# Two-layer modulated transformer trunk with windowed, differential and dense attention

A Trainium2 kernel in Tile, and a series of changes to it. Each change is traced through the code, then its result is given.

The kernel runs 512 sample and 128 prompt tokens through an even and an odd layer, keeping activations feature-major in 16 tiles that are split into a high and a low float32r part, so that each projection takes three matmuls per weight block. `run_tiles` streams weights and accumulates each output column outside `trans` in two PSUM halves of 320 tokens, while `run_pairs` computes pairs of columns from precombined forms. Attention and normalisation are Python generators in the lists `prep` and `attn`, which `slot` advances between quarters of a projection, except that a run with `mid` advances `attn` inside the quarters. Rows that do not stay in SBUF pass through DRAM tiles such as `ydram`, `vdram` and `xdram`. The framework derives all waits from the traced reads and writes, and a new tile of a tag waits until the slot's earlier tile has been released.

## The kernel

This version passes the check below. Parts that the changes do not touch are left out, as marked.

~~~python
import math
from contextlib import ExitStack
import ml_dtypes
import numpy as np
import concourse.bass as bass
import concourse.tile as tile
from concourse import mybir
from concourse._compat import with_exitstack
F32 = mybir.dt.float32
F32R = mybir.dt.float32r
BF16 = mybir.dt.bfloat16
AF = mybir.ActivationFunctionType
ALU = mybir.AluOpType
AX = mybir.AxisListType
PSUM = bass.MemoryType.PSUM
DRAM = bass.MemoryType.DRAM
P = 128
D = 2048
KT = D // P
NS = 512
NP = 128
NT = NS + NP
HALF = NT // 2
CTX = 256
EPS = 1e-6
DONE = object()
LAM_INIT = 0.8 - 0.6 * math.exp(-0.3 * 1)
SCALE = P ** -0.5
SPLIT = slice(NS, NT)
EV = {n: o for n, o in zip(("q", "k", "v", "g", "u", "b", "c", "h"),
                           (0, 1024, 1280, 1536, 2560, 3584, 4608, 5632))}
OD = {n: o for n, o in zip(("cq", "ck", "cv", "cg", "dq", "dk", "dv", "dg"),
                           (0, 1024, 2048, 3072, 4096, 5120, 5376, 5632))}
P_BUFS = 4
W_BUFS = 4
TRANS = [0, 1, 4, 5, 6, 7]
GRACE = 3
RAW_AHEAD = 5
SPLIT_AHEAD = 3
FILL0 = 1.68
@with_exitstack
def trunk_kernel(ctx: ExitStack, tc: tile.TileContext, I: dict, O: dict):
    nc = tc.nc
    V, A, PE, G = nc.vector, nc.scalar, nc.tensor, nc.gpsimd
    const = ctx.enter_context(tc.tile_pool(name="const", bufs=1))
    hpool = ctx.enter_context(tc.tile_pool(name="h", bufs=1))
    wpool = ctx.enter_context(tc.tile_pool(name="w", bufs=W_BUFS))
    small = ctx.enter_context(tc.tile_pool(name="small", bufs=4))
    dram = ctx.enter_context(tc.tile_pool(name="scratch", bufs=1, space=DRAM))
    pproj = ctx.enter_context(tc.tile_pool(name="pproj", bufs=1, space=PSUM))
    pS = ctx.enter_context(tc.tile_pool(name="pS", bufs=1, space=PSUM))
    pT = ctx.enter_context(tc.tile_pool(name="pT", bufs=2, space=PSUM))
    def psT():
        return pT.tile([P, 512], F32, tag="T", name="T")
# ... lines 55 to 57 left out
    def open_pool(name):
        pools[name] = tc.tile_pool(name=name, bufs=1, reuse_waits="tile")
        pools["cur"] = pools[name].__enter__()
    def close(name):
        pools.pop(name).__exit__(None, None, None)
    SIZE = {"xr": (NT, 3), "w8": (KT // 2 * P, 4), "sx": (KT // 2 * P, 1), "sf": (KT // 2 * P, 1)}
    def lay_out(tags):
        for tag in tags.split():
            n, bufs = SIZE.get(tag, (6 * HALF, 1))
            pools["cur"].tile([P, n], F32, tag=tag, name=tag, bufs=bufs)
    ident = const.tile([P, P], F32, name="ident")
    half = const.tile([P, 8], F32, name="half")
    V.memset(half, -0.5)
    sT = const.tile([P, KT, 32], F32, name="sT")
    V.memset(sT, 0.0)
    vec = const.tile([P, 160], F32, name="vec")
    open_pool("start")
    sp = pre = pools["cur"]
    rows_a = wpool.tile([P, P], F32, tag="raw", name="rows_a")
    def x_load(b):
        src = I["x_sample"][0, b * P:(b + 1) * P, :] if b < 4 else I["x_prompt"][0]
        ts = []
        for g in range(2):
            ts.append(hpool.tile([P, 1024], F32, tag=f"h{15 - 2 * b - g}", name="xb"))
# ... lines 82 to 89 left out
    rows_b = wpool.tile([P, P], F32, tag="raw", name="rows_b")
# ... lines 91 to 95 left out
    ada_t = [pre.tile([P, 2048], F32, name=f"ada{i}") for i in range(4)]
    ada_sb = pre.tile([P, 512], F32, name="ada_sb")
    h_t = [pre.tile([P, NT], F32, name=f"ht{i}") for i in range(2)]
    th = wpool.tile([32, P], F32, tag="raw", name="th")
# ... lines 100 to 111 left out
    ones = const.tile([P, 32], F32, name="ones")
    V.memset(ones, 1.0)
    mod = [const.tile([P, 48, 2], F32, name=f"mod{l}") for l in range(2)]
    gsc = [const.tile([P, KT, 2], F32, name=f"gsc{l}") for l in range(2)]
    hgt = [const.tile([P, KT, 2], F32, name=f"hgt{l}") for l in range(2)]
    nhgt = [const.tile([P, KT, 2], F32, name=f"nhgt{l}") for l in range(2)]
# ... lines 118 to 133 left out
    def ada_on_pe(l, cb, h=0, n=4):
# ... lines 135 to 149 left out
        red = small.tile([P, n, 2], F32, tag="red", name="red", bufs=2)
# ... lines 151 to 154 left out
    def ada_on_dve(blocks):
        for l, cb in blocks:
            ap = pools["ada"]
            acc = [ap.tile([P, 1024], F32, tag=f"acc{c}", name=f"acc{c}", bufs=1) for c in range(2)]
            for kt in range(KT):
                w = ap.tile([P, 1024], F32, tag="adaw", name="adaw", bufs=3)
# ... lines 161 to 168 left out
            for b in range(2):
# ... lines 170 to 174 left out
                sb = ap.tile([P, 256], F32, tag="sb", name="ada_sb2", bufs=1)
# ... lines 176 to 184 left out
    def split(hi, lo, x):
        A.activation(hi, x, AF.Copy)
        V.tensor_sub(lo, x, hi)
    hs, ht = {}, {}
    def new_h(k):
        t = hpool.tile([P, 2, NT], F32R, tag=f"h{k}", name=f"h{k}")
        hs[k], ht[k] = (t[:, 0, :], t[:, 1, :]), t
        return hs[k]
    def load_raw(w_ap, col, qd, js=(0, 4)):
        raw = wpool.tile([P, js[1] - js[0], P], F32, tag="raw", name="raw")
# ... lines 195 to 198 left out
    def split_w(raw):
        wh = wpool.tile(raw.shape, F32R, tag="wh", name="wh")
        wl = wpool.tile(raw.shape, F32R, tag="wl", name="wl")
# ... lines 202 to 204 left out
    HV = ((0, slice(0, HALF)), (1, slice(HALF, NT)))
    last_mm = [None]
    def proj_q(pp, part, qd, pos, halves=HV, alone=False, js=(0, 4)):
        wh, wl = part
        for half_i, sl in halves:
            ps = pp[half_i][:, 0:HALF]
            for j in range(*js):
                hi, lo = hs[qd * 4 + j]
                i = j - js[0]
                PE.matmul(ps, wh[:, i, :], hi[:, sl], start=(j == js[0] if alone else (pos == 0 and j == 0)), stop=False)
                PE.matmul(ps, wh[:, i, :], lo[:, sl], start=False, stop=False)
                last_mm[0] = PE.matmul(ps, wl[:, i, :], hi[:, sl], start=False,
                                       stop=(j == js[1] - 1 if alone else (pos == 3 and j == 3)))
    FIFTHS = (7, 13, 19, 26, 32)
    def proj_parts(pp, part, qd):
        wh, wl = part
        n = 8 * qd
        for half_i, sl in HV:
            ps = pp[half_i][:, 0:HALF]
            for j in range(4):
# ... lines 225 to 228 left out
                n += 1
                yield n
    def new_pp(i):
        if i == 2:
            t = pS.tile([P, 1024], F32, tag="S", name="Sp")
            return t[:, 0:512], t[:, 512:1024]
        return tuple(pproj.tile([P, 512], F32, tag=f"p{h}{i}", name=f"p{h}") for h in "ab")
    prep, attn = [], []
    class Task:
        def __init__(self, steps, *tags):
            self.steps, self.tags = steps, tags
        def __next__(self):
            return next(self.steps)
    def release(tag):
        while any(tag in getattr(g, "tags", ()) for g in attn):
            advance(attn, 1)
    def advance(queue, n):
        for g in queue[:n]:
            if next(g, DONE) is DONE:
                queue.remove(g)
    def drain(queue):
        while queue:
            advance(queue, 1)
    credit = [0.0]
    def slot(fill=None, rate=0.0, attend=True):
        advance(prep, len(prep))
        if attend:
            advance(attn, 1)
        credit[0] += rate
        while credit[0] >= 1.0:
            next(fill, None)
            credit[0] -= 1.0
    def run_tiles(jobs, w_ap, make_h, fill=None, rate=0.0, ahead=None, order=(0, 1, 2, 3), before=None,
                  last=None, by_half=False, mid=False, trans=[], grace=0, cut=None, summed=None, led=None, freed=None):
        if trans:
            lp = tc.tile_pool(name="lead", bufs=1, side="right")
            lead_pool = lp.__enter__()
            sums = {n: lead_pool.tile([P, NT], F32, name=f"sum{n}") for n in trans}
            held = [n for n in range(2 + len(trans)) if n not in trans]
            leads = [n for m in range(len(held) + 1) for n in trans[m:m + 1] + held[m:m + 1]]
            leads += trans[len(held) + 1:]
        else:
            leads, held, lp = list(range(min(3, len(jobs)))), [], None
        lead = len(leads)
        pps = {n: (sums[n][:, 0:HALF], sums[n][:, HALF:NT]) if n in trans
               else new_pp(1 + held.index(n) if trans else n) for n in leads}
        units = [(pos, qd, js) for pos, qd in enumerate(order) for js in (cut or [(0, 4)])]
        for ui, (pos, qd, js) in enumerate(units):
            raws = {n: load_raw(w_ap, jobs[n][0], qd, js) for n in leads[:W_BUFS]}
            parts = {n: split_w(raws[n]) for n in raws}
            for hv in [HV[:1], HV[1:]] if by_half and pos == 0 else [HV]:
                for k in range(4 * qd + js[0], 4 * qd + js[1]):
                    make_h(k, hv) if by_half else make_h(k)
                for n in leads:
                    if ahead and n == leads[1] and ui + 1 < len(units):
# ... lines 284 to 311 left out
        def begin(fn, pp):
            g = fn(pp)
            if g is not None:
                prep.append(g)
                advance(prep, 1)
# ... lines 317 to 325 left out
        if lead == len(jobs):
            def go_on():
# ... lines 328 to 330 left out
                slot()
                return pending or prep
            return go_on
        run_ahead(0)
# ... lines 335 to 337 left out
        else:
            n = pending.pop(0)
            begin(jobs[n][1], pps[n])
        for i in range(lead, len(jobs)):
            fn = jobs[i][1]
            pp = new_pp((i - lead) % 2)
            split_last = last is not None and i == len(jobs) - 1
            for qd in range(4):
                if mid:
                    for n in proj_parts(pp, parts[t], qd):
                        if n in FIFTHS:
                            advance(attn, 1)
                else:
                    proj_q(pp, parts[t], qd, qd, HV[:1] if split_last else HV)
                if before and qd == 0:
                    before(i)
                t += 1
                run_ahead(t)
                if pending and not prep:
                    n = pending.pop(0)
                    begin(jobs[n][1], pps[n])
                slot(fill, 0.0 if lp else rate, not mid)
            if split_last:
                first = last(pp, 0)
                next(first)
                for qd in range(4):
                    proj_q(pp, parts[t - 4 + qd], qd, qd, HV[1:])
                    next(first, None)
                for _ in last(pp, 1):
                    pass
# ... lines 368 to 377 left out
    def run_pairs(cols, w_ap, mov, room, begin, out, tail):
        ap = pools["cur"]
        W8 = KT // 2
        def load8(tag, col, k0, bufs):
            t = ap.tile([P, W8, P], F32, tag=tag, name=tag, bufs=bufs)
            nc.sync.dma_start(t, w_ap[k0 * P:(k0 + W8) * P, col:col + P].rearrange("(k p) n -> p k n", p=P))
            return t
        st8 = {}
        def load(p, name):
            if p >= len(cols):
                return
            c0, c1 = cols[p]
            if name == "A22":
                st8[p, name] = [load_raw(w_ap, c1, qd) for qd in (2, 3)]
            else:
                st8[p, name] = load8("w8", c1 if name == "A21" else c0, 8 if name == "A12" else 0, 4)
        def halves(t):
            return [t[:, 0:4, :], t[:, 4:8, :]]
        def operand(p, name):
# ... lines 397 to 399 left out
            if name == "N5":
                x = st8["x"] = ap.tile([P, W8, P], F32, tag="sx", name="sx", bufs=1)
# ... lines 402 to 404 left out
            if name == "P6":
                V.tensor_add(st8["x"], st8["x"], a("A11"))
                f = st8["f"] = ap.tile([P, W8, P], F32, tag="sf", name="sf", bufs=1)
# ... lines 408 to 417 left out
        MOV = {"Q1": "B11", "N5": "T1", "P6": "T2", "Q2": "B21", "P7": "T3", "Q3": "B22", "P4": "T4"}
        BANK = {"N5": "pb0", "Q3": "pb0", "Q2": "pb1"}
# ... lines 420 to 449 left out
        for i, (p, name) in enumerate(seq):
            bank, rows_, new = BANK.get(name, f"pa{(p + 1) % 2}"), mov[MOV[name]], name in ("Q1", "N5", "Q2")
            if new:
                banks[bank] = pproj.tile([P, 512], F32, tag=bank, name="pq")[:, 0:HALF]
# ... lines 454 to 476 left out
    def stage(ap, pp):
        s = ap.tile([P, NT], F32, tag="stg", name="stg", bufs=2)
        for i, sl in HV:
            A.copy(s[:, sl], pp[i][:, 0:HALF])
        return s
    def to_rows(src, sample):
        t = psT()
        for i, b in enumerate(range(4) if sample else (4,)):
            PE.transpose(t[:, i * P:(i + 1) * P], src(b), ident)
        return t if sample else t[:, 0:P]
    def cols_of(t):
        return lambda b: t[:, b * P:(b + 1) * P]
    def gate(ap, pp, dst):
        t = ap.tile([P, NT], F32, tag="stg", name="gt_t", bufs=2)
        for i, sl in HV:
            A.activation(t[:, sl], pp[i][:, 0:HALF], AF.Tanh, scale=0.5)
            V.scalar_tensor_tensor(out=dst[:, sl], in0=t[:, sl], scalar=1.0, in1=pp[i][:, 0:HALF],
                                   op0=ALU.add, op1=ALU.mult)
    def k_gen(ap, pp, tag, src, gain, new_out, then=None, more=0):
        raw = ap.tile([P, 2, P], F32, tag="ctxk", name="ctxk", bufs=1)
        nc.sync.dma_start(raw, src.rearrange("(c p) d -> p c d", p=P))
        x = stage(ap, pp)
        yield
        ss = small.tile([P, 5], F32, tag="ss", name="ss")
        kg = ap.tile([P, 5, P], F32, tag="rp", name="kg", bufs=3)
        junk = ap.tile([P, P], F32, tag="junk", name="junk", bufs=1)
        for sample in (True, False):
            t = to_rows(cols_of(x), sample)
            for i, b in enumerate(range(4) if sample else (4,)):
                A.activation(junk, t[:, i * P:(i + 1) * P], AF.Square, accum_out=ss[:, b:b + 1])
            if sample:
                V.tensor_mul(kg[:, 0:4, :], t.rearrange("p (b f) -> p b f", b=4),
                             gain[:, None, :].to_broadcast([P, 4, P]))
            else:
                V.tensor_mul(kg[:, 4, :], t, gain)
        r = small.tile([P, 5], F32, tag="r", name="r")
        V.tensor_scalar(ss, ss, 1.0 / P, EPS, ALU.mult, ALU.add)
        G.tensor_tensor(r, ss, half[:, 0:5], op=ALU.pow)
        V.tensor_mul(kg, kg, r[:, :, None].to_broadcast([P, 5, P]))
        nc.gpsimd.dma_start(new_out, kg[:, 4, :])
        m1 = ap.tile([P, 4, P], F32, tag="rp", name="m1", bufs=3)
        m2 = ap.tile([P, 4, P], F32, tag="rp", name="m2", bufs=3)
        x = kg[:, 0:4, :].rearrange("p b (a h f) -> p (b a) h f", a=2, h=2)
        y = m1.rearrange("p b (a h f) -> p (b a) h f", a=2, h=2)
        z = m2.rearrange("p b (a h f) -> p (b a) h f", a=2, h=2)
        V.tensor_mul(y, x, cosR[:, :, None, :].to_broadcast([P, 8, 2, 32]))
        V.scalar_tensor_tensor(out=z[:, :, 0, :], in0=x[:, :, 1, :], scalar=-1.0, in1=sinR,
                               op0=ALU.mult, op1=ALU.mult)
        V.tensor_mul(z[:, :, 1, :], x[:, :, 0, :], sinR)
        V.tensor_add(m1, m1, m2)
        for _ in range(2 + more):
            yield
        release(tag)
        hi, lo = (ap.tile([P, 896], F32R, tag=tag + t, name=tag + t) for t in "hl")
        st[tag] = (hi, lo)
        t = psT()
        for c in range(2):
            PE.transpose(t[:, c * P:(c + 1) * P], raw[:, c, :], ident)
        split(hi[:, 0:CTX], lo[:, 0:CTX], t[:, 0:CTX])
        t = to_rows(lambda b: m1[:, b, :], True)
        split(hi[:, CTX:CTX + NS], lo[:, CTX:CTX + NS], t)
        t = to_rows(lambda b: kg[:, b, :], False)
        split(hi[:, CTX + NS:CTX + NT], lo[:, CTX + NS:CTX + NT], t)
        if then:
            prep.append(then())
    def q_gen(ap, pp, tag, gain, then=None, wait=True):
        x = ap.tile([P, NT], F32, tag="stg", name="qx", bufs=2)
        sq = ap.tile([P, NT], F32, tag="stg", name="qsq", bufs=2)
# ... lines 545 to 547 left out
        sw = ap.tile([P, NS], F32, tag="rp", name="qsw", bufs=3)
# ... lines 549 to 551 left out
        m = ap.tile([P, NS], F32, tag="rp", name="qm", bufs=3)
# ... lines 553 to 559 left out
        sb = ap.tile([96, 256], F32, tag="qs", name="qs", bufs=1)
# ... lines 561 to 566 left out
        u = small.tile([P, 6], F32, tag="ss", name="u")
# ... lines 568 to 570 left out
        r6 = small.tile([P, 6], F32, tag="r" + tag, name="r" + tag, bufs=1)
        G.tensor_tensor(r6, u, half[:, 0:6], op=ALU.pow)
        r = [r6[:, c:c + 1] for c in (0, 3, 1, 4, 5)]
        hi, lo = (ap.tile([P, NT], F32R, tag=tag + t, name=tag + t) for t in "hl")
# ... lines 575 to 579 left out
    def ctx_load(ap, src, w):
        raw = ap.tile([P, 2, w], F32, tag="ctxv", name="ctxv", bufs=1)
        nc.sync.dma_start(raw, src.rearrange("(c p) d -> p c d", p=P))
        return raw
    def v_rows(ap, x, hi, lo, cols, new_out):
# ... lines 585 to 587 left out
        vp = ap.tile([P, P], F32, tag="vp", name="vp", bufs=1)
# ... lines 589 to 591 left out
    def v_tiles(ap, w):
        release("v")
        st["v"] = tuple(ap.tile([P, 7, w], F32R, tag=t, name=t) for t in ("vh", "vl"))
        return st["v"]
    def v_gen(ap, pp, src, new_out):
        x = stage(ap, pp)
        yield
# ... lines 599 to 601 left out
    def v_load(i):
        t = pools["cur"].tile([P, NT], F32, tag="vraw", name="vraw", bufs=1)
        nc.sync.dma_start(t, vdram[i])
        return t
    def v_kept(ap, first, raw, idx, new_out, then):
        w = len(idx) * P
        x = first
# ... lines 609 to 617 left out
    def soft(ap, width, s, n, rsc, nsink=None, sink=None):
        nm = small.tile([P, 1], F32, tag="nm", name="nm")
# ... lines 620 to 624 left out
        p = ap.tile([P, width], F32, tag="P", name="p", bufs=P_BUFS)
        l = small.tile([P, 1], F32, tag="l", name="l")
        A.activation(p[:, 0:n], s, AF.Exp, scale=rsc, bias=nm, accum_out=l)
        if sink is not None:
            es = small.tile([P, 1], F32, tag="es", name="es")
            A.activation(es, sink, AF.Exp, bias=nm)
            V.tensor_add(l, l, es)
        rl = small.tile([P, 1], F32, tag="rl", name="rl")
        V.reciprocal(rl, l)
        return p, rl, l
    def pt_group(ap, pieces):
# ... lines 636 to 639 left out
        hi = ap.tile([P, 512], F32R, tag="pth", name="pth", bufs=2)
        lo = ap.tile([P, 512], F32R, tag="ptl", name="ptl", bufs=2)
        split(hi[:, 0:n], lo[:, 0:n], t[:, 0:n])
        return hi, lo
    def scores(q, blk, k, segs, masks=()):
        s = pS.tile([P, 1024], F32, tag="S", name="S")
# ... lines 646 to 655 left out
    PROMPT_SEGS = [(0, CTX + NS - P, 2 * P)]
    DENSE_SEGS = [(128, 0, 384), (512, 384, 384)]
# ... lines 658 to 693 left out
        def score(u, j):
            segs, masks, lo, hi, _ = plan(u)
            q = qs[j]
            s = scores(q, u, k, segs, masks)
            p, rl, _ = soft(ap, width, s[:, lo:hi], hi - lo, q[2][u], *sinks[j])
            A.activation(p[:, 0:hi - lo], p[:, 0:hi - lo], AF.Copy, scale=rl)
            ps.setdefault(u, []).append(p)
# ... lines 701 to 716 left out
    CS = ((0, slice(0, HALF), slice(0, HALF), 0),
          (1, slice(HALF, NS), slice(0, NS - HALF), 0),
          (1, slice(NS, NT), slice(NS - HALF, HALF), 1))
    TOKS = ((slice(0, NS), 0), (SPLIT, 1))
    band = const.tile([P, 3, P], BF16, name="band")
    mask_lo, mask_hi, identb = (band[:, i, :] for i in range(3))
    tables = const.tile([P, 1536], F32, name="tables")
    cosR, sinR = (tables[:, o:o + 256].rearrange("p (b f) -> p b f", f=32) for o in (0, 256))
    cosT, sinT = tables[:, 512:1024], tables[:, 1024:1536]
    gain_rows = const.tile([P, 3, P], F32, name="gain_rows")
    gains = {n: vec[:, 154 + i:155 + i] for i, n in enumerate(("a_q_norm", "c_q_norm", "d_q_norm"))}
    gains.update({n: gain_rows[:, i, :] for i, n in enumerate(("a_k_norm", "c_k_norm", "d_k_norm"))})
    sink = const.tile([P, 8], F32, name="sink")
    nsink = const.tile([P, 8], F32, name="nsink")
    nlam = const.tile([P, 1], F32, name="nlam")
    fill0 = ada_on_dve([(0, 8), (0, 10), (1, 4), (1, 0), (1, 6), (1, 2), (1, 8), (1, 10)])
    ydram = [dram.tile([P, NT], F32, name=f"yd{k}") for k in range(KT)]
    x0dram = [dram.tile([P, 4 * NT + 1], F32, name=f"x0d{g}") for g in range(4)]
    xdram = [dram.tile([P, NT], F32, name=f"xd{k}") for k in range(KT)]
    vdram = [dram.tile([P, NT], F32, name=f"vd{k}") for k in range(10)]
    hdram = [dram.tile([P, 2, HALF], F32R, name=f"hd{k}") for k in range(8)]
    y = [None] * KT
    st = {}
    def save_y(*ks):
        for k in ks:
            nc.gpsimd.dma_start(ydram[k], y[k])
    def y_maker(tags, width, held=()):
        def make(k):
            if k in held:
                drain(attn)
                t = y[k]
            else:
                t = pools["cur"].tile([P, width], F32, tag=tags[k % len(tags)], name="yin", bufs=4 // len(tags))[:, 0:NT]
                nc.sync.dma_start(t, ydram[k])
# ... lines 751 to 753 left out
    xTm = [sp.tile([P, 4 * NT + 1], F32, name=f"xT{g}") for g in range(4)]
    xT = [t[:, 0:4 * NT].rearrange("p (j t) -> p j t", j=4) for t in xTm]
    rx = sp.tile([P, 5], F32, name="rx")
    rows = tables[:, 0:NT]
    def x_block(b, ts):
        s4 = small.tile([P, 2], F32, tag="s4", name="s4")
        for g in range(4):
# ... lines 761 to 766 left out
            if g % 2 == 0:
                junk = pS.tile([P, 1024], F32, tag="S", name="sqj")
                A.activation(junk, ts[g // 2], AF.Square, accum_out=s4[:, g // 2:g // 2 + 1])
        ss = small.tile([P, 1], F32, tag="nm", name="ssx")
# ... lines 771 to 773 left out
    def x_rows(bs):
# ... lines 775 to 777 left out
        A.copy(rows[:, bs[0] * P:(bs[-1] + 1) * P], t[:, 0:len(bs) * P])
    def ada_group(g, js):
        for cb in (4 + g, g):
            ada_on_pe(0, cb, js[0] // 2, js[1] - js[0])
# ... lines 782 to 792 left out
    def h0_maker(k):
# ... lines 794 to 799 left out
        for sl, c in TOKS:
            A.activation(hi[:, sl], t[:, sl], AF.Identity, bias=mod[0][:, k, c:c + 1])
            V.scalar_tensor_tensor(out=lo[:, sl], in0=t[:, sl], scalar=mod[0][:, k, c:c + 1], in1=hi[:, sl],
                                   op0=ALU.add, op1=ALU.subtract)
        if k == KT - 1:
            nc.sync.dma_start(tables, I["k_tables"])
            V.tensor_scalar(nsink, sink, -1.0, None, ALU.mult)
    def keep(ui, n, pp):
        g = {(6, 0): 0, (6, 4): 1, (7, 0): 2, (7, 4): 3}.get((ui, n))
        if g is not None:
            V.tensor_copy(xTm[g][:, 4 * NT:], pp[1][:, 0:1])
            nc.gpsimd.dma_start(x0dram[g], xTm[g])
    def even_start():
        close("start")
        open_pool("even")
    def ada_start():
        pools["ada_"] = tc.tile_pool(name="ada", bufs=1, side="right")
        pools["ada"] = pools["ada_"].__enter__()
    def k_job(tag, src, gain, new_out, *a):
        return lambda pp: k_gen(pools["cur"], pp, tag, src, gains[gain], new_out, *a)
    def v_job(src, new_out, *a):
        return lambda pp: v_gen(pools["cur"], pp, src, new_out, *a)
    def q_job(tag, gain, then=None):
        return lambda pp: q_gen(pools["cur"], pp, tag, gains[gain], then)
    def y_pair(i, bufs=2):
        t = pools["cur"].tile([P, 2, NT], F32, tag="y", name="y", bufs=bufs)
# ... lines 826 to 829 left out
        def f(pp):
            if i - i % 2 not in gated:
                gated[i - i % 2] = y_pair(i - i % 2)
            gate(pools["cur"], pp, y[i])
        return f
    def pair_then(width, kk, i, gated):
        def then():
            t = gated[i] if i in gated else y_pair(i)
            def emit(blk, o):
                d, o = t[:, :, blk * P:(blk + 1) * P], o.rearrange("p (j q) -> p j q", j=2)
                if i in gated:
                    V.tensor_mul(d, o, d)
                else:
                    A.copy(d, o)
            def done():
                if i in gated:
                    save_y(i, i + 1)
            sinks = [(nsink[:, j:j + 1], sink[:, j:j + 1]) for j in (i, i + 1)]
            return Task(pair_gen(pools["cur"], width, st[kk], st["v"], (st["q0"], st["q1"]), True, emit, done, sinks),
                        kk, "v", "q0", "q1")
        return then
    def late_gate_job(i, load=False):
        def f(pp):
            ap = pools["cur"]
            if load:
                y[i] = ap.tile([P, NT], F32, tag="vraw", name="yl", bufs=1)
                nc.sync.dma_start(y[i], ydram[i])
            elif i < 8:
                drain(attn)
            t = ap.tile([P, NT], F32, tag="stg", name="gt_t", bufs=2)
            g = ap.tile([P, NT], F32, tag="rp", name="gg", bufs=3)
            for j, sl in HV:
                A.activation(t[:, sl], pp[j][:, 0:HALF], AF.Tanh, scale=0.5)
                V.scalar_tensor_tensor(out=g[:, sl], in0=t[:, sl], scalar=1.0, in1=pp[j][:, 0:HALF],
                                       op0=ALU.add, op1=ALU.mult)
            V.tensor_mul(y[i], y[i], g)
            save_y(i)
        return f
    def u_job(pp):
        st["u"] = stage(pools["cur"], pp)
    def c_job(i):
        def f(pp):
            ap = pools["cur"]
            z = ap.tile([P, 644], F32, tag="z", name="z", bufs=1)
            for c in (0, 513, 514, 643):
                V.memset(z[:, c:c + 1], 0.0)
            u = st["u"]
            V.tensor_mul(z[:, 1:1 + HALF], pp[0][:, 0:HALF], u[:, 0:HALF])
            V.tensor_mul(z[:, 1 + HALF:1 + NS], pp[1][:, 0:NS - HALF], u[:, HALF:NS])
            V.tensor_mul(z[:, 515:643], pp[1][:, NS - HALF:HALF], u[:, SPLIT])
            t = ap.tile([P, 642], F32, tag="rp", name="cv", bufs=3)
            V.tensor_scalar(t, z[:, 0:642], conv_w[:, 0, i:i + 1], None, ALU.mult)
            for j in (1, 2):
                V.scalar_tensor_tensor(out=t, in0=z[:, j:j + 642], scalar=conv_w[:, j, i:i + 1], in1=t,
                                       op0=ALU.mult, op1=ALU.add)
            st["cv"] = t
        return f
    def b_job(i):
        def f(pp):
            if i % 2 == 0:
                y_pair(8 + i)
            t, d = st["cv"], y[8 + i]
            V.tensor_mul(d[:, 0:HALF], pp[0][:, 0:HALF], t[:, 0:HALF])
            V.tensor_mul(d[:, HALF:NS], pp[1][:, 0:NS - HALF], t[:, HALF:NS])
            V.tensor_mul(d[:, SPLIT], pp[1][:, NS - HALF:HALF], t[:, 514:642])
        return f
    jobs = []
    def b_tiles(i):
        for n, fn in (("u", u_job), ("c", c_job(i)), ("b", b_job(i)), ("h", late_gate_job(8 + i))):
            jobs.append((EV[n] + i * P, fn))
    for i in range(4):
        kv, h = i // 2, 2 * i
        if i % 2 == 0:
            jobs.append((EV["k"] + kv * P, k_job("k0", I["cache_a_k"][0, 0, kv], "a_k_norm", O["new_a_k"][0, 0, kv],
                                                         None, 1)))
            jobs.append((EV["v"] + kv * P, v_job(I["cache_a_v"][0, 0, kv], O["new_a_v"][0, 0, kv])))
        jobs.append((EV["q"] + h * P, q_job("q0", "a_q_norm")))
        jobs.append((EV["q"] + (h + 1) * P, q_job("q1", "a_q_norm", pair_then(640, "k0", h, gated))))
        b_tiles(i)
        for j in (h, h + 1):
            jobs.append((EV["g"] + j * P, late_gate_job(j) if i else gate_job(j)))
    for i in range(4, 8):
        b_tiles(i)
    u0, c0, b0, h0, g0, g1 = jobs[4:10]
    jobs[0:10] = [u0, c0, jobs[0], jobs[1], g0, jobs[2], jobs[3], g1, b0, h0]
    run_tiles(jobs, I["ev_w_in"][0], h0_maker, fill0, FILL0, ada_group, trans=TRANS, grace=GRACE, cut=((0, 2), (2, 4)),
              summed=keep, led=even_start, freed=ada_start)
    drain(prep)
    for _ in fill0:
        pass
    close("ada_")
    N_SINGLE = (4, 4)
    room = [tables[:, i * HALF:(i + 1) * HALF] for i in range(4)]
    W_OUT = [I["ev_w_out"][0], I["od_w_out"][0]]
    T, t1 = [], []
    HX = (1, 0)
    def big(tag, shape=(P, NT), dtype=F32, bufs=1):
        n = 6 * HALF if tag[0] == "T" else 8 * P
        return pools["cur"].tile([P, n], dtype, tag=tag, name=tag, bufs=bufs)
# ... lines 929 to 938 left out
    def forms():
        f = None
        def load(j):
            ts = [big("w8", bufs=4)[:, 0:NT] for _ in range(2)]
            for i in range(2):
                nc.sync.dma_start(ts[i], ydram[j + 8 * i])
            return ts
        T.clear()
        t1.clear()
        nxt = load(0)
        for j in range(8):
            (ya, yb), nxt = nxt, (load(j + 1) if j < 7 else None)
            b11, b12, b21, b22 = (t[:, HV[h][1]] for t in (ya, yb) for h in HX)
            x = big("sx")[:, 0:3 * HALF]
            if f is None:
                f = big("sf")
            d = room[j] if j < 4 else f[:, (j - 4) * HALF:(j - 3) * HALF] if j < 7 else b11
            make_form(x, d, b11, b12, b21, b22, big(f"T{j}", dtype=F32R))
            yield
    def res_load(l, n):
        st["xr", n] = pools["cur"].tile([P, NT], F32, tag="xr", name="xr", bufs=3)
        nc.sync.dma_start(st["xr", n], xdram[n] if l else x0dram[n // 4][:, n % 4 * NT:(n % 4 + 1) * NT])
    def res_sum(l, n, src, cs, g=None):
        xr = st["xr", n]
        for i, dsl, ssl, c in cs:
            V.scalar_tensor_tensor(out=xr[:, dsl], in0=src[:, ssl], scalar=(g or hgt)[l][:, n, c:c + 1],
                                   in1=xr[:, dsl], op0=ALU.mult, op1=ALU.add)
    def late_yin(k):
        t = pools["cur"].tile([P, NT], F32, tag="xr", name="yin", bufs=3)
        nc.sync.dma_start(t, ydram[k])
        split(*new_h(k), t)
    def half_of(k0, i):
        sl = HV[HX[i]][1]
        return lambda j: (hs[k0 + j][0][:, sl], hs[k0 + j][1][:, sl])
    def form_of(i):
        return lambda j: (T[j][:, 0, i * HALF:(i + 1) * HALF], T[j][:, 1, i * HALF:(i + 1) * HALF])
    def project(w, cols, n0, maker, job, begin, out, tail, by_half=False):
        go_on = run_tiles([(cols[n], job(n)) for n in range(3)], w, maker, order=(0, 2, 1, 3), by_half=by_half)
        quarters = [(cols[n], qd) for n in range(3, n0) for qd in range(4)]
# ... lines 978 to 1007 left out
        drain(prep)
    def project_out(l, maker, finish, last, tail):
        n0 = N_SINGLE[l]
        def job(n):
            def f(pp):
                res_load(l, n)
                for i in range(2):
                    res_sum(l, n, pp[i], CS[:1] if i == 0 else CS[1:])
                for _ in range(1 + 2 * l):
                    yield
                finish(n)
# ... lines 1019 to 1023 left out
        def begin(p):
            for t in range(2):
                res_load(l, n0 + 2 * p + t)
        seen = set()
        def out(p, t, c, a, b):
            n, h = n0 + 2 * p + t, HX[c]
            if b is not None:
                V.tensor_add(b, a, b)
            res_sum(l, n, a if b is None else b, CS[1:] if h else CS[:1], nhgt if t else hgt)
            if n >= KT - 2:
                last(t, h)
            elif n in seen:
                prep.append(later(n))
            seen.add(n)
        project(W_OUT[l], [n * P for n in range(KT)], n0, maker, job, begin, out, tail)
    make_y0 = y_maker(("q0h", "q0l", "q1h", "q1l"), NT)
    def mid_tile(n):
        return pools["cur"].tile([P, NT], F32, tag=n, name=n, bufs=1)
# ... lines 1042 to 1074 left out
    def norm_half(n, h):
# ... lines 1076 to 1080 left out
        ss = small.tile([P, 3], F32, tag="ss", name="ss1")
        r = small.tile([P, 3], F32, tag="r", name="r1")
# ... lines 1083 to 1090 left out
        for _ in range(1 + h):
            yield
        rt = psT()
        with tc.issue_after(last_mm[0].ins) if h else ExitStack():
            for b, (o, w) in enumerate(((0, P), (P, P), (2 * P, HALF - 2 * P))):
                PE.matmul(rt[:, o:o + w], r[:, b:b + 1].to_broadcast([P, P]), ident[:, P - w:P], start=True, stop=True)
        if h == 0:
            st["rbc"] = big("sf")[:, 0:NT]
        A.copy(st["rbc"][:, sl], rt[:, 0:HALF])
    x1 = [None] * KT
    def x1_tail(name):
        if name == "Q2":
# ... lines 1103 to 1109 left out
    def h1_maker(k, hv):
# ... lines 1111 to 1128 left out
        for sl, c in toks:
            V.scalar_tensor_tensor(out=lo[:, sl], in0=t[:, sl], scalar=mod[1][:, k, c:c + 1], in1=hi[:, sl],
                                   op0=ALU.add, op1=ALU.subtract)
        if len(hv) == 2 or hv[0][0] == 1:
            if k < 8:
                nc.gpsimd.dma_start(hdram[k], ht[k][:, :, HV[HX[1]][1]])
            made.add(k)
        if k == KT - 1 and hv[-1][0] == 1:
            attn.append(forms1())
    def forms1():
        T.clear()
        t1.clear()
        for j, tag in enumerate((3, 4, 5, 6, 7, 1, 2, 0)):
            while j + 8 not in made:
                yield
            for k in (j, j + 8):
                for sl, c in TOKS:
                    A.activation(x1[k][:, sl], x1[k][:, sl], AF.Identity, bias=mod[1][:, k, c:c + 1])
            b11, b12, b21, b22 = (x1[k][:, HV[h][1]] for k in (j, j + 8) for h in HX)
            x = big("sx")[:, 0:3 * HALF]
            if j in (4, 6):
                st["d"] = mid_tile("sq" if j == 4 else "acc")
            d = room[j] if j < 4 else st["d"][:, j % 2 * HALF:(j % 2 + 1) * HALF]
            make_form(x, d, b11, b12, b21, b22, big(f"T{tag}", dtype=F32R))
            yield
    FRONT = [("g", i) for i in range(10, 16)] + [t for a, b in ((6, 0), (0, 2), (2, 4))
                                                for t in (("v", a), ("v", a + 1), ("g", b), ("g", b + 1))] +         [("v", i) for i in (4, 5, 8, 9)]
    N_FRONT = 6
    def front_col(kind, i):
        return (OD["cv"] + i * P if i < 8 else OD["dv"] + (i - 8) * P) if kind == "v" else \
            (OD["cg"] + i * P if i < 8 else OD["dg"] + (i - 8) * P)
    def kept(n):
        st["kept", n] = pools["cur"].tile([P, NT], F32, tag="xr", name="kept", bufs=3)
    def keep_tile(n):
        kind, i = FRONT[n]
        nc.gpsimd.dma_start((vdram if kind == "v" else ydram)[i], st["kept", n])
    def gate_of(dst, src, sign=1):
        A.activation(dst, src, AF.Tanh, scale=0.5)
        V.scalar_tensor_tensor(out=dst, in0=dst, scalar=1.0, in1=src, op0=ALU.add if sign > 0 else ALU.subtract,
                               op1=ALU.mult)
    def front_job(n):
        def f(pp):
            kept(n)
            for i, sl in HV:
                gate_of(st["kept", n][:, sl], pp[i][:, 0:HALF])
            keep_tile(n)
# ... lines 1175 to 1204 left out
    def odd_start():
        ap = pools["cur"]
        lam4 = ap.tile([P, 4, P], F32, tag="rp", name="lam4", bufs=3)
        nc.sync.dma_start(lam4, I["c_lambda"][0].rearrange("a d -> (a d)").partition_broadcast(P)
                          .rearrange("p (a d) -> p a d", a=4))
        lp = ap.tile([P, 2, P], F32, tag="rp", name="lp", bufs=3)
        V.tensor_mul(lp, lam4[:, 0:4:2, :], lam4[:, 1:4:2, :])
        ls = small.tile([P, 2], F32, tag="ls", name="ls", bufs=1)
        V.tensor_reduce(ls, lp, axis=AX.X, op=ALU.add)
        le = small.tile([P, 2], F32, tag="le", name="le", bufs=1)
        A.activation(le, ls, AF.Exp)
        V.tensor_sub(nlam, le[:, 1:2], le[:, 0:1])
        V.tensor_scalar(nlam, nlam, -LAM_INIT, None, ALU.add)
        con = ap.tile([P, 2 * P], F32, name="con")
        st["con"] = con
        nc.sync.dma_start(con, I["c_out_norm"][0].partition_broadcast(P))
        V.tensor_scalar(con, con, 1.0 - LAM_INIT, None, ALU.mult)
# ... lines 1222 to 1227 left out
    def diff_gen(ap, h, v, ks, qs, late):
# ... lines 1229 to 1231 left out
        def score(u, m):
            segs, masks, lo, hi, _ = blk_plan(u, False)
            n = hi - lo
            q = qs[m]
            s = scores(q, u, ks[m], segs)
            maps.append(soft(ap, 768, s[:, lo:hi], n, q[2][u]))
            if m == 0:
                return
            pp, rr, ll = zip(*maps)
            maps.clear()
            w = small.tile([P, 1], F32, tag="w", name="w")
            V.scalar_tensor_tensor(out=w, in0=ll[0], scalar=nlam, in1=rr[1], op0=ALU.mult, op1=ALU.mult)
            V.scalar_tensor_tensor(out=pp[0][:, 0:n], in0=pp[1][:, 0:n], scalar=w, in1=pp[0][:, 0:n],
                                   op0=ALU.mult, op1=ALU.add)
            ps[u], rls[u] = pp[0], rr[0]
        def groups(u):
            n = len(blk_plan(u, False)[4])
            pts[u] = [pt_group(ap, [ps[u][:, i * P:(i + 1) * P] for i in range(c0, min(c0 + 4, n))])
                      for c0 in range(0, n, 4)]
        def weigh(u):
# ... lines 1252 to 1259 left out
            on = ap.tile([P, 256], F32, tag="on", name="on", bufs=2)
            A.activation(on, o, AF.Copy, scale=rls[u])
            ssq = small.tile([P, 1], F32, tag="ssq", name="ssq")
            junk = ap.tile([P, 256], F32, tag="junk2", name="junk2")
            A.activation(junk, on, AF.Square, accum_out=ssq)
            V.tensor_scalar(ssq, ssq, 1.0 / 256, EPS, ALU.mult, ALU.add)
            rn = small.tile([P, 1], F32, tag="rn", name="rn")
# ... lines 1267 to 1269 left out
        def out(u):
            x = psT()
            for j in range(2):
                PE.transpose(x[:, j * P:(j + 1) * P], ons[u][:, j * P:(j + 1) * P], ident)
            d, x = t[:, :, u * P:(u + 1) * P], x[:, 0:256].rearrange("p (j q) -> p j q", j=2)
            if late:
                A.copy(d, x)
            else:
                V.tensor_mul(d, x, d)
        for u in range(7):
            if u < 5:
# ... lines 1281 to 1283 left out
            yield
            if u >= 2:
                out(u - 2)
# ... lines 1287 to 1292 left out
        save_y(2 * h, 2 * h + 1)
    def v_then(w, src, idx, new_out, then):
        def load(pp=None):
            st["vfirst"] = v_load(idx[0]), ctx_load(pools["cur"], src, w)
        def gen():
            return v_kept(pools["cur"], *st["vfirst"], idx, new_out, then)
        return load, gen
    def diff_then(n, h):
        def then():
            q = "ab"[n % 2]
            return Task(diff_gen(pools["cur"], h, st["v"], (st["k0"], st["k1"]), (st["q0" + q], st["q1" + q]), n == 0),
                        "k0", "k1", "v", "q0" + q, "q1" + q)
        return then
    def dense_then(n):
        def then():
            q, k, i = "ab"[n % 2], f"k{n // 2}", 8 + 2 * n
            def gen():
                t = gated_y(i, n == 0)
                def emit(blk, o):
# ... lines 1312 to 1314 left out
                    else:
                        V.tensor_mul(d, o, d)
                yield from pair_gen(pools["cur"], 768, *args, False, emit, lambda: save_y(i, i + 1), [(), ()])
            args = st[k], st["v"], (st["q0" + q], st["q1" + q])
            return Task(gen(), k, "v", "q0" + q, "q1" + q)
        return then
    def with_load(load, job):
        def f(pp):
            load()
            return job(pp)
        return f
    jobs = []
    heads = (3, 0, 1, 2)
    for n, h in enumerate(heads):
        load, vgen = v_then(256, I["cache_c_v"][0, 0, h], (2 * h, 2 * h + 1), O["new_c_v"][0, 0, h], diff_then(n, h))
        for m in range(2):
            jobs.append((OD["cq"] + (m * 4 + h) * P, q_job(f"q{m}" + "ab"[n % 2], "c_q_norm")))
        for m in range(2):
            job = k_job(f"k{m}", I["cache_c_k"][0, 0, m, h], "c_k_norm", O["new_c_k"][0, 0, m, h], *((vgen, 1 - min(n, 1)) if m else (None, 1)))
            jobs.append((OD["ck"] + (m * 4 + h) * P, job if m else with_load(load, job)))
    for n in range(4):
        kv, q = n // 2, "ab"[n % 2]
        jobs.append((OD["dq"] + 2 * n * P, q_job("q0" + q, "d_q_norm")))
        jobs.append((OD["dq"] + (2 * n + 1) * P, q_job("q1" + q, "d_q_norm", dense_then(n) if n % 2 else None)))
        if n % 2 == 0:
            load, vgen = v_then(P, I["cache_d_v"][0, 0, kv], (8 + kv,), O["new_d_v"][0, 0, kv], dense_then(n))
            jobs.append((OD["dk"] + kv * P, with_load(load, k_job(f"k{kv}", I["cache_d_k"][0, 0, kv], "d_k_norm",
                                                                  O["new_d_k"][0, 0, kv], vgen))))
    for i in (6, 7, 8, 9):
        jobs.append((front_col("g", i), late_gate_job(i, True)))
    run_tiles(jobs, I["od_w_in"][0], lambda k: odd_start() if k == 8 else None, mid=True)
    drain(prep)
    advance(attn, 1)
    def y1_maker(k):
        if k == 4:
            drain(attn)
            close("odd")
            open_pool("fin")
            lay_out("T7 T6 xr T5 w8 sx sf T4")
            attn.append(forms())
        if k % 8 >= 4:
            late_yin(k)
        else:
            t = pools["cur"].tile([P, 768], F32, tag="P", name="yin", bufs=P_BUFS)[:, 0:NT]
            nc.sync.dma_start(t, ydram[k])
            split(*new_h(k), t)
    def rows_out(n):
        xr = st["xr", n]
        ot = pools["cur"].tile([P, 5, P], F32, tag="ot", name="ot", bufs=2)
        A.copy(ot[:, 0:4, :], to_rows(cols_of(xr), True).rearrange("p (b f) -> p b f", b=4))
        A.copy(ot[:, 4, :], to_rows(cols_of(xr), False))
        nc.gpsimd.dma_start(O["y_sample"][0, :, n * P:(n + 1) * P].rearrange("(b p) d -> p b d", p=P), ot[:, 0:4, :])
# ... lines 1367 to 1370 left out
    def rows_last(t, h):
# ... lines 1372 to 1376 left out
        if h == 0:
            st["ot"] = pools["cur"].tile([P, 5, P], F32, tag="ot", name="ot", bufs=2)
# ... lines 1379 to 1389 left out
_INS = ["x_prompt", "x_sample", "cache_a_k", "cache_a_v", "cache_c_k", "cache_c_v", "cache_d_k", "cache_d_v",
        "c", "c_ctx", "norm_g", "ada_w", "ada_b", "ev_w_in", "ev_w_out", "a_q_norm", "a_k_norm", "a_sink",
        "b_conv", "od_w_in", "od_w_out", "c_q_norm", "c_k_norm", "c_lambda", "c_out_norm", "d_q_norm", "d_k_norm"]
_OUTS = {"y_prompt": (1, 128, 2048), "y_sample": (1, 512, 2048),
# ... lines 1394 to 1410 left out
def kernel(**inputs):
# ... lines 1412 to 1417 left out
    for name, a in data.items():
        arrays[f"in_{name}"] = a
        I[name] = nc.dram_tensor(f"in_{name}", a.shape, mybir.dt.from_np(a.dtype), kind="ExternalInput").ap()
    for name, shape in _OUTS.items():
        O[name] = nc.dram_tensor(f"out_{name}", shape, F32, kind="ExternalOutput").ap()
# ... lines 1423 to 1427 left out
~~~

## The check

Each version is built for the chip and then run in the instruction-level simulator with its race detector on. The run must end, and the outputs must be finite and agree with the reference within bounds. A version can fail by a data race (a PSUM bank conflict among them), a semaphore race, a deadlock, NaN or inf, wrong values, a read of memory that it has not written, or a refusal by the build. The simulator fills memory that was never written with NaN and refuses most reads of bytes that still belong to an earlier tile. Tile gives a tile its slot at its first write; tiles of one tag take their slots in the order in which the code first writes them, while other ready work may be reordered; a deadlock over slots is found when the kernel is built.

## Change 1, to the kernel above

~~~diff
--- before.py
+++ after.py
@@ -233,7 +233,7 @@
             t = pS.tile([P, 1024], F32, tag="S", name="Sp")
             return t[:, 0:512], t[:, 512:1024]
         return tuple(pproj.tile([P, 512], F32, tag=f"p{h}{i}", name=f"p{h}") for h in "ab")
-    prep, attn = [], []
+    prep, attn, early = [], [], []
     class Task:
         def __init__(self, steps, *tags):
             self.steps, self.tags = steps, tags
@@ -251,6 +251,7 @@
             advance(queue, 1)
     credit = [0.0]
     def slot(fill=None, rate=0.0, attend=True):
+        advance(early, len(early))
         advance(prep, len(prep))
         if attend:
             advance(attn, 1)
@@ -259,7 +260,8 @@
             next(fill, None)
             credit[0] -= 1.0
     def run_tiles(jobs, w_ap, make_h, fill=None, rate=0.0, ahead=None, order=(0, 1, 2, 3), before=None,
-                  last=None, by_half=False, mid=False, trans=[], grace=0, cut=None, summed=None, led=None, freed=None):
+                  last=None, by_half=False, mid=False, trans=[], grace=0, cut=None, summed=None, led=None, freed=None,
+                  n_lead=3):
         if trans:
             lp = tc.tile_pool(name="lead", bufs=1, side="right")
             lead_pool = lp.__enter__()
@@ -268,11 +270,11 @@
             leads = [n for m in range(len(held) + 1) for n in trans[m:m + 1] + held[m:m + 1]]
             leads += trans[len(held) + 1:]
         else:
-            leads, held, lp = list(range(min(3, len(jobs)))), [], None
+            leads, held, lp = list(range(n_lead)), [], None
         lead = len(leads)
         pps = {n: (sums[n][:, 0:HALF], sums[n][:, HALF:NT]) if n in trans
                else new_pp(1 + held.index(n) if trans else n) for n in leads}
-        units = [(pos, qd, js) for pos, qd in enumerate(order) for js in (cut or [(0, 4)])]
+        units = [(pos, qd, js) for pos, qd in enumerate(order) for js in (cut or [(0, 4)])] if leads else []
         for ui, (pos, qd, js) in enumerate(units):
             raws = {n: load_raw(w_ap, jobs[n][0], qd, js) for n in leads[:W_BUFS]}
             parts = {n: split_w(raws[n]) for n in raws}
@@ -335,7 +337,7 @@
         t = 0
         if before:
             settle()
-        else:
+        elif pending:
             n = pending.pop(0)
             begin(jobs[n][1], pps[n])
         for i in range(lead, len(jobs)):
@@ -492,13 +494,17 @@
             A.activation(t[:, sl], pp[i][:, 0:HALF], AF.Tanh, scale=0.5)
             V.scalar_tensor_tensor(out=dst[:, sl], in0=t[:, sl], scalar=1.0, in1=pp[i][:, 0:HALF],
                                    op0=ALU.add, op1=ALU.mult)
-    def k_gen(ap, pp, tag, src, gain, new_out, then=None, more=0):
+    def k_gen(ap, pp, tag, src, gain, new_out, then=None, more=0, places=None):
+        def place(c, b, name):
+            if places is None:
+                return ap.tile([P, b, P], F32, tag="rp", name=name, bufs=3)
+            return places[:, c:c + b, :]
         raw = ap.tile([P, 2, P], F32, tag="ctxk", name="ctxk", bufs=1)
         nc.sync.dma_start(raw, src.rearrange("(c p) d -> p c d", p=P))
-        x = stage(ap, pp)
+        x = stage(ap, pp) if places is None else pp
         yield
         ss = small.tile([P, 5], F32, tag="ss", name="ss")
-        kg = ap.tile([P, 5, P], F32, tag="rp", name="kg", bufs=3)
+        kg = place(0, 5, "kg")
         junk = ap.tile([P, P], F32, tag="junk", name="junk", bufs=1)
         for sample in (True, False):
             t = to_rows(cols_of(x), sample)
@@ -514,8 +520,7 @@
         G.tensor_tensor(r, ss, half[:, 0:5], op=ALU.pow)
         V.tensor_mul(kg, kg, r[:, :, None].to_broadcast([P, 5, P]))
         nc.gpsimd.dma_start(new_out, kg[:, 4, :])
-        m1 = ap.tile([P, 4, P], F32, tag="rp", name="m1", bufs=3)
-        m2 = ap.tile([P, 4, P], F32, tag="rp", name="m2", bufs=3)
+        m1, m2 = place(5, 4, "m1"), place(9, 4, "m2")
         x = kg[:, 0:4, :].rearrange("p b (a h f) -> p (b a) h f", a=2, h=2)
         y = m1.rearrange("p b (a h f) -> p (b a) h f", a=2, h=2)
         z = m2.rearrange("p b (a h f) -> p (b a) h f", a=2, h=2)
@@ -734,6 +739,7 @@
     x0dram = [dram.tile([P, 4 * NT + 1], F32, name=f"x0d{g}") for g in range(4)]
     xdram = [dram.tile([P, NT], F32, name=f"xd{k}") for k in range(KT)]
     vdram = [dram.tile([P, NT], F32, name=f"vd{k}") for k in range(10)]
+    rdram = [dram.tile([P, NT], F32, name=f"rd{k}") for k in range(4)]
     hdram = [dram.tile([P, 2, HALF], F32R, name=f"hd{k}") for k in range(8)]
     y = [None] * KT
     st = {}
@@ -1152,16 +1158,20 @@
             make_form(x, d, b11, b12, b21, b22, big(f"T{tag}", dtype=F32R))
             yield
     FRONT = [("g", i) for i in range(10, 16)] + [t for a, b in ((6, 0), (0, 2), (2, 4))
-                                                for t in (("v", a), ("v", a + 1), ("g", b), ("g", b + 1))] +         [("v", i) for i in (4, 5, 8, 9)]
+                                                for t in (("v", a), ("v", a + 1), ("g", b), ("g", b + 1))] + \
+        [("r", i) for i in range(4)] + [("v", i) for i in (4, 5, 8, 9)]
     N_FRONT = 6
+    FIRST = [OD[n] + (m * 4 + 3) * P for n in ("cq", "ck") for m in range(2)]
     def front_col(kind, i):
+        if kind == "r":
+            return FIRST[i]
         return (OD["cv"] + i * P if i < 8 else OD["dv"] + (i - 8) * P) if kind == "v" else \
             (OD["cg"] + i * P if i < 8 else OD["dg"] + (i - 8) * P)
     def kept(n):
         st["kept", n] = pools["cur"].tile([P, NT], F32, tag="xr", name="kept", bufs=3)
     def keep_tile(n):
         kind, i = FRONT[n]
-        nc.gpsimd.dma_start((vdram if kind == "v" else ydram)[i], st["kept", n])
+        nc.gpsimd.dma_start({"v": vdram, "g": ydram, "r": rdram}[kind][i], st["kept", n])
     def gate_of(dst, src, sign=1):
         A.activation(dst, src, AF.Tanh, scale=0.5)
         V.scalar_tensor_tensor(out=dst, in0=dst, scalar=1.0, in1=src, op0=ALU.add if sign > 0 else ALU.subtract,
@@ -1330,7 +1340,7 @@
         for m in range(2):
             jobs.append((OD["cq"] + (m * 4 + h) * P, q_job(f"q{m}" + "ab"[n % 2], "c_q_norm")))
         for m in range(2):
-            job = k_job(f"k{m}", I["cache_c_k"][0, 0, m, h], "c_k_norm", O["new_c_k"][0, 0, m, h], *((vgen, 1 - min(n, 1)) if m else (None, 1)))
+            job = k_job(f"k{m}", I["cache_c_k"][0, 0, m, h], "c_k_norm", O["new_c_k"][0, 0, m, h], vgen if m else None)
             jobs.append((OD["ck"] + (m * 4 + h) * P, job if m else with_load(load, job)))
     for n in range(4):
         kv, q = n // 2, "ab"[n % 2]
@@ -1350,7 +1360,6 @@
             drain(attn)
             close("odd")
             open_pool("fin")
-            lay_out("T7 T6 xr T5 w8 sx sf T4")
             attn.append(forms())
         if k % 8 >= 4:
             late_yin(k)
~~~

This adds an early queue, an n_lead argument, a places option in k_gen and four "r" columns stored to rdram, removes the c_k jobs' extra yields, and drops lay_out from y1_maker. Two things are to be checked: whether fin tiles placed at first use get slots without a circular wait on odd tiles, and whether k_gen's earlier release(tag) leaves every diff_gen Task its own k0 and k1.

At k == 4 `drain(attn)` and `close("odd")` stand before `open_pool("fin")`. `project` uses order `(0, 2, 1, 3)`, so tiles 0-3 and 8-11, which take odd "P" slots, are traced earlier, and 4-7 and 12-15 take "xr". Every access to an odd tile is thus traced before the first fin write. A fin tile over odd bytes waits only for earlier work, and no such work needs a fin tile. `lay_out` wrote nothing; its sizes and counts (3 xr, 4 w8, one sx, sf and each T) are those that `late_yin`, `big` and `run_pairs` request.

Every c_k generator now reaches `release(tag)` at its fourth step. From one head's k1 job to the next head's k0 job are three jobs, so 12 slots. Above, heads 0 and 1 had 12 as well (`more` 1 on both sides) and later heads 13, with the same two V rows. `diff_then` captures `st["k0"]` and `st["k1"]` within that span, and `release` traces the Task out before `hi` and `lo` are written.

`early` stays empty, `n_lead` stays 3, and the "r" columns have their own `rdram` rows.

Verdict: it passes the check.

Result: the version passed the check.

## Change 2, to the kernel above

~~~diff
--- before.py
+++ after.py
@@ -343,10 +343,10 @@
             pp = new_pp((i - lead) % 2)
             split_last = last is not None and i == len(jobs) - 1
             for qd in range(4):
-                if mid:
-                    for n in proj_parts(pp, parts[t], qd):
-                        if n in FIFTHS:
-                            advance(attn, 1)
+                if mid and qd == 1:
+                    proj_q(pp, parts[t], qd, qd, HV[:1])
+                    advance(attn, 1)
+                    proj_q(pp, parts[t], qd, qd, HV[1:])
                 else:
                     proj_q(pp, parts[t], qd, qd, HV[:1] if split_last else HV)
                 if before and qd == 0:
@@ -356,7 +356,7 @@
                 if pending and not prep:
                     n = pending.pop(0)
                     begin(jobs[n][1], pps[n])
-                slot(fill, 0.0 if lp else rate, not mid)
+                slot(fill, 0.0 if lp else rate)
             if split_last:
                 first = last(pp, 0)
                 next(first)
~~~

In the mid run, proj_parts with its FIFTHS steps gives way to proj_q, with one attn step between the halves of quarter 1 and one in every slot. Two things are to be checked: whether each half of pp still receives every matmul once under one start and one stop, and whether the moved attn steps trace save_y of a ydram row before late_gate_job loads it.

`proj_q` starts a half only at `pos == 0 and j == 0` and stops it at `pos == 3 and j == 3`. Quarter 1 calls it for `HV[:1]` and `HV[1:]` with the same `parts[t]`, as `t` rises after both. A half gets 3 matmuls per j, 12 per quarter and 48 in all, under one start and one stop. The attn step between the halves works in pools pS and pT while `pp` lies in pproj. By the Trainium skill's PSUM page a start clears bits only in the bank that it writes.

`FIFTHS` gave one attn step in quarters 0, 1 and 2 and two in quarter 3, each before that quarter's slot. Now there is one in each of the four slots, after `prep`, and one inside quarter 1: again five. For a Task added in slot 1, 2, 3 or 4, the rest of the job gives 5, 3, 2 or 1 steps, against 4, 3, 2 or 0.

So no Task is behind its place in the kernel above when a job's function runs. Rows 6 and 7 belong to the first Task and rows 8 and 9 to `dense_then(0)`; their loads come in jobs 26 to 29 of 30, still traced after the `save_y` that they wait for.

Verdict: it passes the check.

Result: the version passed the check.

## Change 3, on top of change 1

~~~diff
--- before.py
+++ after.py
@@ -34,10 +34,10 @@
 P_BUFS = 4
 W_BUFS = 4
 TRANS = [0, 1, 4, 5, 6, 7]
-GRACE = 3
+GRACE = 5
 RAW_AHEAD = 5
 SPLIT_AHEAD = 3
-FILL0 = 1.68
+FILL0 = 1.77
 @with_exitstack
 def trunk_kernel(ctx: ExitStack, tc: tile.TileContext, I: dict, O: dict):
     nc = tc.nc
@@ -753,7 +753,7 @@
                 t = y[k]
             else:
                 t = pools["cur"].tile([P, width], F32, tag=tags[k % len(tags)], name="yin", bufs=4 // len(tags))[:, 0:NT]
-                nc.sync.dma_start(t, ydram[k])
+                nc.gpsimd.dma_start(t, ydram[k])
             hi, lo = new_h(k)
             split(hi, lo, t)
         return make
@@ -811,7 +811,7 @@
             nc.sync.dma_start(tables, I["k_tables"])
             V.tensor_scalar(nsink, sink, -1.0, None, ALU.mult)
     def keep(ui, n, pp):
-        g = {(6, 0): 0, (6, 4): 1, (7, 0): 2, (7, 4): 3}.get((ui, n))
+        g = {(7, 0): 0, (7, 5): 1, (7, 6): 2, (7, 7): 3}.get((ui, n))
         if g is not None:
             V.tensor_copy(xTm[g][:, 4 * NT:], pp[1][:, 0:1])
             nc.gpsimd.dma_start(x0dram[g], xTm[g])
@@ -911,10 +911,15 @@
             jobs.append((EV["v"] + kv * P, v_job(I["cache_a_v"][0, 0, kv], O["new_a_v"][0, 0, kv])))
         jobs.append((EV["q"] + h * P, q_job("q0", "a_q_norm")))
         jobs.append((EV["q"] + (h + 1) * P, q_job("q1", "a_q_norm", pair_then(640, "k0", h, gated))))
-        b_tiles(i)
+        if i == 0:
+            b_tiles(0)
+        else:
+            b_tiles(i + 1)
         for j in (h, h + 1):
             jobs.append((EV["g"] + j * P, late_gate_job(j) if i else gate_job(j)))
-    for i in range(4, 8):
+        if i == 0:
+            b_tiles(1)
+    for i in range(5, 8):
         b_tiles(i)
     u0, c0, b0, h0, g0, g1 = jobs[4:10]
     jobs[0:10] = [u0, c0, jobs[0], jobs[1], g0, jobs[2], jobs[3], g1, b0, h0]
@@ -971,7 +976,7 @@
                                    in1=xr[:, dsl], op0=ALU.mult, op1=ALU.add)
     def late_yin(k):
         t = pools["cur"].tile([P, NT], F32, tag="xr", name="yin", bufs=3)
-        nc.sync.dma_start(t, ydram[k])
+        nc.gpsimd.dma_start(t, ydram[k])
         split(*new_h(k), t)
     def half_of(k0, i):
         sl = HV[HX[i]][1]
@@ -1328,6 +1333,13 @@
             args = st[k], st["v"], (st["q0" + q], st["q1" + q])
             return Task(gen(), k, "v", "q0" + q, "q1" + q)
         return then
+    def gate_job1(i):
+        def f(pp):
+            g = pools["cur"].tile([P, NT], F32, tag="rp", name="gg", bufs=3)
+            for j, sl in HV:
+                gate_of(g[:, sl], pp[j][:, 0:HALF])
+            nc.gpsimd.dma_start(ydram[i], g)
+        return f
     def with_load(load, job):
         def f(pp):
             load()
@@ -1335,12 +1347,40 @@
         return f
     jobs = []
     heads = (3, 0, 1, 2)
-    for n, h in enumerate(heads):
-        load, vgen = v_then(256, I["cache_c_v"][0, 0, h], (2 * h, 2 * h + 1), O["new_c_v"][0, 0, h], diff_then(n, h))
+    def k_args(m, h):
+        return f"k{m}", I["cache_c_k"][0, 0, m, h], "c_k_norm", O["new_c_k"][0, 0, m, h]
+    def c_then(n):
+        h = heads[n]
+        return v_then(256, I["cache_c_v"][0, 0, h], (2 * h, 2 * h + 1), O["new_c_v"][0, 0, h], diff_then(n, h))
+    def first_head():
+        ap = pools["cur"]
+        raws = []
+        for i in (2, 0, 3, 1):
+            raws.append(ap.tile([P, 768], F32, tag="P", name="first", bufs=P_BUFS)[:, 0:NT])
+            nc.gpsimd.dma_start(raws[-1], rdram[i])
+        load, vgen = c_then(0)
+        load()
+        k0, q0, k1, q1 = raws
+        def queries():
+            yield from [None] * 2
+            for m, x in enumerate((q0, q1)):
+                yield from q_gen(ap, (x[:, 0:HALF], x[:, HALF:NT]), f"q{m}a", gains["c_q_norm"])
+        def keys():
+            yield from [None] * 2
+            for m, x in enumerate((k0, k1)):
+                tag, src, gain, new_out = k_args(m, heads[0])
+                yield from k_gen(ap, x, tag, src, gains[gain], new_out,
+                                 more=1, places=ap.tile([P, 14, P], F32, tag="vh", name="kpl"))
+            yield from vgen()
+        early.extend([keys(), queries()])
+        advance(early, 2)
+    for n in range(1, 4):
+        h = heads[n]
+        load, vgen = c_then(n)
         for m in range(2):
             jobs.append((OD["cq"] + (m * 4 + h) * P, q_job(f"q{m}" + "ab"[n % 2], "c_q_norm")))
         for m in range(2):
-            job = k_job(f"k{m}", I["cache_c_k"][0, 0, m, h], "c_k_norm", O["new_c_k"][0, 0, m, h], vgen if m else None)
+            job = k_job(*k_args(m, h), *((vgen, 0) if m else (None, 1)))
             jobs.append((OD["ck"] + (m * 4 + h) * P, job if m else with_load(load, job)))
     for n in range(4):
         kv, q = n // 2, "ab"[n % 2]
@@ -1350,9 +1390,12 @@
             load, vgen = v_then(P, I["cache_d_v"][0, 0, kv], (8 + kv,), O["new_d_v"][0, 0, kv], dense_then(n))
             jobs.append((OD["dk"] + kv * P, with_load(load, k_job(f"k{kv}", I["cache_d_k"][0, 0, kv], "d_k_norm",
                                                                   O["new_d_k"][0, 0, kv], vgen))))
-    for i in (6, 7, 8, 9):
+    for i in (6, 7, 9):
         jobs.append((front_col("g", i), late_gate_job(i, True)))
-    run_tiles(jobs, I["od_w_in"][0], lambda k: odd_start() if k == 8 else None, mid=True)
+    jobs.insert(2, (front_col("g", 8), gate_job1(8)))
+    odd_start()
+    first_head()
+    run_tiles(jobs, I["od_w_in"][0], None, mid=True, n_lead=0)
     drain(prep)
     advance(attn, 1)
     def y1_maker(k):
@@ -1360,12 +1403,13 @@
             drain(attn)
             close("odd")
             open_pool("fin")
+            lay_out("T7 T6 xr T5 w8 sx sf T4")
             attn.append(forms())
         if k % 8 >= 4:
             late_yin(k)
         else:
             t = pools["cur"].tile([P, 768], F32, tag="P", name="yin", bufs=P_BUFS)[:, 0:NT]
-            nc.sync.dma_start(t, ydram[k])
+            nc.gpsimd.dma_start(t, ydram[k])
             split(*new_h(k), t)
     def rows_out(n):
         xr = st["xr", n]
~~~

The first odd head is now fed from rdram through early, gate column 8 moves to gate_job1, b_tiles and keep are reordered, lay_out returns, and several loads change queue. Two things are to be checked: whether keys and queries free their P, vh and rp tiles before later writers need those slots, and whether the gate stored in ydram[8] is multiplied into that row before save_y(8, 9) overwrites it.

`first_head` fills the four "P" slots with k0, q0, k1, q1 from `rdram`. Their readers are `keys` and `queries`; a later `soft` tile waits for those reads, which wait for no `soft`. The two `kpl` tiles and the V tile share the one "vh" slot, and `keys` traces them in turn: the first `k_gen` ends with its splits before the second writes `kg`, and `vgen()` follows both. `gate_job1` takes one "rp" tile and stores it at once. These slots come free.

`gate_job1(8)` stores a gate in `ydram[8]`, and `late_gate_job` now runs for `(6, 7, 9)` only. Rows 8 and 9 are produced by `dense_then(0)`, where i = 8, through one flag, `gated_y(i, n == 0)`, and `save_y(i, i + 1)`. In the version it starts from, both rows were multiplied afterwards by `late_gate_job`, so this pair delivers ungated attention. `dense_then` is untouched, and row 9 still relies on that.

So `save_y(8, 9)` puts an ungated row 8 over the stored gate, and no job multiplies it later. Row 8 enters `od_w_out` without its gate, making `y_prompt` and `y_sample` wrong, while the k and v caches do not read `ydram`.

Verdict: it gives wrong values.

Result: the version gave wrong values.

~~~text
output 0 (1, 128, 2048): relative error 3.698e-02 (under 2e-2 is asked for); farthest at (0, 93, 1520): 0.3870019316673279 for 0.951990008354187
output 1 (1, 512, 2048): relative error 2.004e-01 (under 2e-2 is asked for); farthest at (0, 126, 202): -1.71559476852417 for 3.5462512969970703
output 2 (1, 1, 2, 128, 128): relative error 5.552e-07 (under 2e-2 is asked for); farthest at (0, 0, 0, 56, 58): -0.6642767786979675 for -0.6642795205116272
output 3 (1, 1, 2, 128, 128): relative error 5.698e-07 (under 2e-2 is asked for); farthest at (0, 0, 0, 31, 14): 2.215258836746216 for 2.215261936187744
output 4 (1, 1, 2, 4, 128, 128): relative error 6.863e-07 (under 2e-2 is asked for); farthest at (0, 0, 1, 3, 77, 32): 0.0643596425652504 for 0.06436382234096527
[cut]
~~~

## Change 4, on top of change 1

~~~diff
--- before.py
+++ after.py
@@ -1171,7 +1171,7 @@
         st["kept", n] = pools["cur"].tile([P, NT], F32, tag="xr", name="kept", bufs=3)
     def keep_tile(n):
         kind, i = FRONT[n]
-        nc.gpsimd.dma_start({"v": vdram, "g": ydram, "r": rdram}[kind][i], st["kept", n])
+        nc.gpsimd.dma_start((vdram if kind == "v" else ydram)[i], st["kept", n])
     def gate_of(dst, src, sign=1):
         A.activation(dst, src, AF.Tanh, scale=0.5)
         V.scalar_tensor_tensor(out=dst, in0=dst, scalar=1.0, in1=src, op0=ALU.add if sign > 0 else ALU.subtract,
@@ -1287,13 +1287,14 @@
             else:
                 V.tensor_mul(d, x, d)
         for u in range(7):
+            if u >= 2:
+                out(u - 2)
             if u < 5:
                 score(u, 0)
             if 1 <= u < 6:
                 groups(u - 1)
-            yield
-            if u >= 2:
-                out(u - 2)
+            if u < 6:
+                yield
             if u < 5:
                 score(u, 1)
             if 1 <= u < 6:
@@ -1335,12 +1336,38 @@
         return f
     jobs = []
     heads = (3, 0, 1, 2)
-    for n, h in enumerate(heads):
-        load, vgen = v_then(256, I["cache_c_v"][0, 0, h], (2 * h, 2 * h + 1), O["new_c_v"][0, 0, h], diff_then(n, h))
+    def k_args(m, h):
+        return f"k{m}", I["cache_c_k"][0, 0, m, h], "c_k_norm", O["new_c_k"][0, 0, m, h]
+    def c_then(n):
+        h = heads[n]
+        return v_then(256, I["cache_c_v"][0, 0, h], (2 * h, 2 * h + 1), O["new_c_v"][0, 0, h], diff_then(n, h))
+    def first_head():
+        ap = pools["cur"]
+        raws = []
+        for i in (2, 0, 3, 1):
+            raws.append(ap.tile([P, 768], F32, tag="P", name="first", bufs=P_BUFS)[:, 0:NT])
+            nc.sync.dma_start(raws[-1], rdram[i])
+        load, vgen = c_then(0)
+        load()
+        k0, q0, k1, q1 = raws
+        def queries():
+            for m, x in enumerate((q0, q1)):
+                yield from q_gen(ap, (x[:, 0:HALF], x[:, HALF:NT]), f"q{m}a", gains["c_q_norm"])
+        def keys():
+            for m, x in enumerate((k0, k1)):
+                tag, src, gain, new_out = k_args(m, heads[0])
+                yield from k_gen(ap, x, tag, src, gains[gain], new_out,
+                                 places=ap.tile([P, 14, P], F32, tag="vh", name="kpl"))
+            yield from vgen()
+        early.extend([keys(), queries()])
+        advance(early, 2)
+    for n in range(1, 4):
+        h = heads[n]
+        load, vgen = c_then(n)
         for m in range(2):
             jobs.append((OD["cq"] + (m * 4 + h) * P, q_job(f"q{m}" + "ab"[n % 2], "c_q_norm")))
         for m in range(2):
-            job = k_job(f"k{m}", I["cache_c_k"][0, 0, m, h], "c_k_norm", O["new_c_k"][0, 0, m, h], vgen if m else None)
+            job = k_job(*k_args(m, h), *((vgen, 0) if m else (None, 1)))
             jobs.append((OD["ck"] + (m * 4 + h) * P, job if m else with_load(load, job)))
     for n in range(4):
         kv, q = n // 2, "ab"[n % 2]
@@ -1352,7 +1379,9 @@
                                                                   O["new_d_k"][0, 0, kv], vgen))))
     for i in (6, 7, 8, 9):
         jobs.append((front_col("g", i), late_gate_job(i, True)))
-    run_tiles(jobs, I["od_w_in"][0], lambda k: odd_start() if k == 8 else None, mid=True)
+    odd_start()
+    first_head()
+    run_tiles(jobs, I["od_w_in"][0], None, mid=True, n_lead=0)
     drain(prep)
     advance(attn, 1)
     def y1_maker(k):
@@ -1360,6 +1389,7 @@
             drain(attn)
             close("odd")
             open_pool("fin")
+            lay_out("T7 T6 xr T5 w8 sx sf T4")
             attn.append(forms())
         if k % 8 >= 4:
             late_yin(k)
~~~

The first odd head is now prepared by first_head from rdram, keep_tile chooses between vdram and ydram, diff_gen calls out(u - 2) earlier, and lay_out returns. Two things are to be checked: whether weigh has filled ons[u - 2] before out(u - 2) reads it, and whether every rdram tile that first_head loads has been written by keep_tile, with the gates in ydram left intact.

`out(u - 2)` moves up across `score(u, 0)`, `groups(u - 1)` and the `yield`. `ons` is filled by `weigh`, and none of these three calls it, so `out` still follows the same `weigh` calls as in the version it starts from. At u = 6 `out(4)` is traced without a yield, and `save_y(2 * h, 2 * h + 1)` comes after it. This place holds.

`first_head` loads `rdram[i]` for i in `(2, 0, 3, 1)` into "P" tiles, and `keys` and `queries` compute head 3 from them. FRONT still holds `("r", 0)` to `("r", 3)`, but `keep_tile` now picks `(vdram if kind == "v" else ydram)[i]`. Kind "r" is not "v", so the four columns go to `ydram[0]` to `ydram[3]`, and `keep_tile` stores nothing into `rdram`. The first load, of `rdram[2]`, meets memory that was never written, which is NaN in every element.

A second fault follows: the "r" entries stand after gates 0 to 3 in FRONT, so they overwrite those gates. Head 3's load comes before any head multiplies by them. A chip would also go wrong, computing head 3 from leftover bytes.

Verdict: it produces NaN or inf.

Result: the version produced NaN or inf.

~~~text
NonfiniteError: rd2_200 has 81920 nan elements, 100%
~~~
